# A change to a kernel

A Trainium2 kernel in raw Bass. Each change is traced through the code before it is run; then its result is given, and at the end why.

## The inputs

From the reference program:

~~~python
D_MODEL = 1024
BATCH = 1
SEQ = 256
DEPTH = 2
HEAD_DIM = 64
BRANCH_WIDTH = 512
N_BRANCH = 4
SSM_HEADS = 8
SSM_HEAD_DIM = 64
SSM_INNER = SSM_HEADS * SSM_HEAD_DIM
SSM_GROUPS = 2
SSM_STATE = 128
SSM_CONV = 4
SSM_CHUNK = 256
SSM_CONV_CH = SSM_INNER + 2 * SSM_GROUPS * SSM_STATE
FOX_HEADS = 8
MOBA_HEADS = 8
MOBA_BLOCK = 256
MOBA_TOPK = 3
MOBA_Q_BLOCK = 64
DSA_HEADS = 8
IDX_HEADS = 4
IDX_DIM = 64
DSA_TOPK = 256
Q_BLOCK = 128
ROPE_THETA = 10000.0
FFN_HIDDEN = -(-8 * D_MODEL // (3 * 256)) * 256
EPS = 1e-6
IN_SPLITS = (
    SSM_INNER, SSM_INNER, SSM_GROUPS * SSM_STATE, SSM_GROUPS * SSM_STATE, SSM_HEADS,
    FOX_HEADS * HEAD_DIM, FOX_HEADS * HEAD_DIM, FOX_HEADS * HEAD_DIM, FOX_HEADS,
    MOBA_HEADS * HEAD_DIM, MOBA_HEADS * HEAD_DIM, MOBA_HEADS * HEAD_DIM,
    DSA_HEADS * HEAD_DIM, DSA_HEADS * HEAD_DIM, DSA_HEADS * HEAD_DIM,
    IDX_HEADS * IDX_DIM, IDX_DIM, IDX_HEADS,
)
D_IN = sum(IN_SPLITS)
MEM_LEN = 256
NORM_EPS = 1e-6
def setup_inputs(seed=0):
    out = dict(first_inputs(seed))
    for name, value in second_inputs(seed + 1).items():
        if name != "x":
            out[name + "_2"] = value
    return out
def setup_inputs(seed=0):
    import zlib
    import numpy as np
    out = dict(_drawn_inputs(seed))
    spreads = {}
    factors = {'b_gate': 4.061,
     'mla_norm_q_2': 8.0,
     'mla_norm_kv_2': 5.012,
     'sg_ln_g_2': 3.588,
     'sg_ln_b_2': 8.0,
     'gla_b_gate_2': 5.486,
     'gla_norm_2': 2.746,
     'dn_norm_2': 3.48,
     'norm_xattn_2': 8.0,
     'norm_mem_2': 5.727}
    for name, (base, spread) in spreads.items():
        noise = np.random.default_rng([zlib.crc32(name.encode()), seed]).standard_normal(out[name].shape)
        drawn = base * np.exp(spread * noise) if base else spread * noise
        out[name] = jnp.asarray(drawn.astype(out[name].dtype))
    for name, factor in factors.items():
        out[name] = (out[name] * factor).astype(out[name].dtype)
    return out
~~~

## The kernel

This version passes the check below. Parts that the changes do not touch are left out, as marked.

~~~python
from contextlib import ExitStack
import numpy as np
import concourse.bass as bass
from concourse import mybir
F32 = mybir.dt.float32
F32R = mybir.dt.float32r
BF16 = mybir.dt.bfloat16
I32 = mybir.dt.int32
U32 = mybir.dt.uint32
ALU = mybir.AluOpType
ACT = mybir.ActivationFunctionType
AX_X = mybir.AxisListType.X
P = 128
SEQ = 256
NT = SEQ // P
# ... lines 16 to 25 left out
C_ID, C_U, C_MT, C_MQ, N_CONST = 0, 128, 640, 768, 896
# ... lines 27 to 54 left out
        same = r[:, None] // (2 * b) == r[None, :] // (2 * b)
# ... lines 56 to 64 left out
def column(ap, n):
    return ap.broadcast_to([ap.shape[0], n])
# ... lines 67 to 128 left out
def first_block(nc, ps, x, con, bfc, a):
    with ExitStack() as ctx:
        place = [29056]
        def at(name, shape, dt=F32, offset=None):
            size = int(np.prod(shape[1:])) * (2 if dt == BF16 else 4)
            if offset is None:
                offset = place[0]
                place[0] = (offset + size + 31) // 32 * 32
            return nc.alloc_sbuf_tensor_at("a_" + name, shape, dt, offset=offset)
# ... lines 138 to 142 left out
        ident = con[:, C_ID:C_ID + P]
        ident_bf, maskT_bf, maskQ_bf = (bfc[:, i, :] for i in range(3))
        tri = con[:, C_U:C_U + NT * SEQ].rearrange("p (t l) -> p t l", t=NT)
# ... lines 146 to 158 left out
        xd = at("xd", [P, 2, NT, W1], offset=base + 16512)
        y = at("y", [P, NT, W1], offset=base + 24704)
        base = place[0]
        ys = at("ys", [P, 4, 4, SEQ])
        rl = at("rl", [P, 4, 384], offset=base + 8192)
        hhi, hlo = (at(n, [P, SPLITS, 2 * SEQ], F32R, offset=base + i * 6144) for i, n in enumerate(("hhi", "hlo")))
        base = place[0]
        fq, fk, fv = at("fq", [P, 4, SEQ]), at("fk", [P, 4, SEQ]), at("fv", [P, NT, W1])
        dq, dk, dv = fq, fk, fv
        merged = at("merged", [P, KD, SEQ], offset=base)
        base = place[0]
        mq, mk, mv = at("mq", [P, 4, SEQ]), at("mk", [P, 4, SEQ]), at("mv", [P, NT, W1])
        sc8 = at("sc8", [P, 8, 384], offset=base + 4096)
        ahi, alo = (at(n, [P, 4, SEQ], F32R, offset=base + i * 4096) for i, n in enumerate(("ahi", "alo")))
        gpost2 = at("gpost2", [P, D], offset=base + 8192)
        probs = at("probs", [P, 8, SEQ])
        xm = probs[:, :, :].rearrange("p (t a) b -> p t (a b)", t=NT)
        base = place[0]
        pT = at("pT", [P, 8, SEQ])
        iqf = at("iqf", [P, 4, SEQ], offset=base)
        cb = at("cb", [P, 2, 384], offset=base + 4096)
        bhi, blo = (at(n, [P, 4, SEQ], F32R, offset=base + i * 4096) for i, n in enumerate(("bhi", "blo")))
        base = place[0]
        z = at("z", [P, NT, W1])
        gpost1 = at("gpost1", [P, D], offset=base)
        ffg = at("ffg", [P, 2, 2 * SEQ], offset=base)
        o = z
# ... lines 186 to 197 stand in the diff
        top8 = at("top8", [P, 8])
        nmx, rsum, rinv = at("nmx", [P, 2, 8]), at("rsum", [P, 2, 8]), at("rinv", [P, 8])
        ssq, msq, rstd = (at(n, [P, 5, 4]) for n in ("ssq", "msq", "rstd"))
        nhalf = at("nhalf", [P, 4])
        assert place[0] <= 229344, place[0]
        dst = dict(xbc=xbcp[:, :, 3:SEQ + 3], iqk=iqf, few=iqf[:, 2:4, :],
                   fq=fq, fk=fk, fv=fv, mq=mq, mk=mk, mv=mv, dq=dq, dk=dk, dv=dv, z=z)
        isct = [isc[:, 0:P], isc[:, P:3 * P]]
        pent = [pen[:, 0:P], pen[:, P:3 * P]]
        rlt = [rl[:, :, 0:P], rl[:, :, P:3 * P]]
        con1_in = sem("con1_in")
        par_in, small_in, gpost_in = sem("par_in"), sem("small_in"), sem("gpost_in")
        landed = [sem(f"landed{i}") for i in range(SLOTS)]
        hi_ok, lo_ok = sem("hi_ok"), sem("lo_ok")
        full, turn_ps, free_a, free_v = (sem(n) for n in ("full", "turn_ps", "free_a", "free_v"))
        par_ps, par_ok = sem("par_ps"), sem("par_ok")
        ssq_ok, msq_ok, rstd_ok = sem("ssq_ok"), sem("msq_ok"), sem("rstd_ok")
        xn_ok, x_ok, tr_ps, nhi_ok, nlo_ok = (sem(n) for n in ("xn_ok", "x_ok", "tr_ps", "nhi_ok", "nlo_ok"))
        conv_ok, silu_ok, init_ok = sem("conv_ok"), sem("silu_ok"), sem("init_ok")
        few_ps, spv, spe, rope_ok = (sem(n) for n in ("few_ps", "spv", "spe", "rope_ok"))
        lcat_ok, cum_ps, cum_ok = sem("lcat_ok"), sem("cum_ps"), sem("cum_ok")
        cb_ps, cb_ok, xs_ps, xs_ok = sem("cb_ps"), sem("cb_ok"), sem("xs_ps"), sem("xs_ok")
        dec_ps, dec_ok, sc_ok = sem("dec_ps"), sem("dec_ok"), sem("sc_ok")
        y_ps, y_free, yt_ok, yt_ps, yt_out = sem("y_ps"), sem("y_free"), sem("yt_ok"), sem("yt_ps"), sem("yt_out")
        ix_ps, ix_rl, isc_ok, pen_ok = sem("ix_ps"), sem("ix_rl"), sem("isc_ok"), sem("pen_ok")
        qk_ps, mx_ok, ex_ok, pt_ps = sem("qk_ps"), sem("mx_ok"), sem("ex_ok"), sem("pt_ps")
# ... lines 224 to 272 left out
        L = ps[:, 4:8, :].rearrange("p b (s w) -> p (b s) w", s=2)
# ... lines 274 to 283 left out
        with nc.Fori(0, DEPTH) as l:
            with nc.Block() as block:
                @block.sync
                def _(sp_):
# ... lines 288 to 295 left out
                    for h, (k, c, source) in enumerate(parts):
# ... lines 297 to 304 left out
                        if h == SLOTS - 1:
                            for i, name in enumerate(("dt_bias", "a_log", "d_skip", "fox_fbias")):
                                sp_.dma_start(small[:, i, :], a[name][bass.ds(l, 1)].broadcast_to([P, 8])
                                              ).then_inc(small_in, 16)
                        if h == H_BR:
                            sp_.wait_ge(ot_ps, 6)
                            sp_.dma_start(gpost1[:, :], a["norm_mix_post"][bass.ds(l, 1)].broadcast_to([P, D])
                                          ).then_inc(gpost_in, 16)
                            sp_.dma_start(gpost2[:, :], a["norm_ffn_post"][bass.ds(l, 1)].broadcast_to([P, D])
                                          ).then_inc(gpost_in, 16)
                @block.tensor
                def _(pe):
# ... lines 317 to 325 left out
                    def turned(e):
                        for t in range(NT):
                            pe.wait_ge(xn_ok, 2 * e + t + 1)
                            for k in range(KD):
                                c = (k % 2) * SEQ + t * P
                                mm = T.transpose(ps[:, 4 * e + k // 2, c:c + P], xm[:, t, k * P:(k + 1) * P], ident)
# ... lines 332 to 354 left out
                                    if t:
                                        mid(i)
                                    for k in range(KD):
                                        for j, (w, x_) in enumerate(triple(i)):
                                            mm = T.matmul(b[:, t * size:(t + 1) * size], x_[:, k, t * P:(t + 1) * P],
                                                          w[:, k, c:c + size], start=k == 0 and j == 0,
                                                          stop=k == KD - 1 and j == 2)
                                        between(i, t, k)
                            mm.then_inc(full, 1)
                    def turn(name, at_, n):
                        src = H_FEW if (name, at_) == ("iqk", 2) else \
                            [j for j in range(N_IN1) if any(p[3:] == (name, at_) for p in IN1[j][2])][0]
                        b = bank(("turn", name, at_))
                        pe.wait_ge(*freed[unit["in", src, 0]])
                        T.matmul(b[:, 0:n * SEQ], rot, dst[name][:, at_:at_ + n, :], start=True, stop=True
                                 ).then_inc(turn_ps, 1)
                    def gate(g):
                        pe.wait_ge(lo_ok, H_GATE + g + 1)
                        b = bank(("gate", g))
                        block_of(b[:, 0:SEQ], H_GATE + g, 0, False, 0)
                        mid(H_GATE + g)
                        block_of(b[:, SEQ:2 * SEQ], H_GATE + g, P, False, 1).then_inc(full, 1)
                    def few_turn():
                        pe.wait_ge(*freed[unit["in", H_FEW, 0]])
                        for t in range(NT):
                            mm = T.transpose(ps[:, 2, t * P:(t + 1) * P], iqf[:, 3, t * P:(t + 1) * P], ident)
                        mm.then_inc(few_ps, 1)
# ... lines 382 to 392 stand in the diff
                        pe.wait_ge(silu_ok, 1)
                        for g in range(2):
                            T.matmul(ps[:, 2 + g, 0:SEQ], xbc[:, 4 + g, 0:P], xbc[:, 6 + g, :], start=True, stop=True)
                            mm = T.matmul(ps[:, 2 + g, SEQ:384], xbc[:, 4 + g, P:SEQ], xbc[:, 6 + g, P:SEQ],
                                          start=True, stop=True)
                        mm.then_inc(cb_ps, 1)
                        for t in range(NT):
                            for b in range(4):
                                mm = T.transpose(ps[:, 4 + t, b * P:(b + 1) * P], xbc[:, b, t * P:(t + 1) * P], ident)
                        mm.then_inc(xs_ps, 1)
                    def decay(r, j):
                        if r == 0:
# ... lines 405 to 415 stand in the diff
                        pe.wait_ge(rope_ok, 2)
                        base = 64 * (h % 2)
                        T.matmul(ps[:, 4 + 2 * (h % 2), (h // 2) * P:(h // 2 + 1) * P],
                                 iqf[base:base + 64, h // 2, 0:P], iqf[base:base + 64, 2, 0:P], start=True, stop=True)
                        T.matmul(ps[:, 5 + 2 * (h % 2), (h // 2) * SEQ:(h // 2 + 1) * SEQ],
                                 iqf[base:base + 64, h // 2, P:SEQ], iqf[base:base + 64, 2, :],
                                 start=True, stop=True).then_inc(ix_ps, 1)
                    def scan_out():
                        pe.wait_ge(cb_ok, 1)
                        pe.wait_ge(sc_ok, 2)
                        for t in range(NT):
                            for h in range(8):
                                for s in range(t + 1):
                                    c = (t * P) if s == 0 else SEQ
                                    mm = T.matmul(ps[:, 2 + t, h * 64:(h + 1) * 64], sc8[:, h, c:c + P],
                                                  xd[:, 0, s, h * 64:(h + 1) * 64], start=s == 0, stop=s == t)
                        mm.then_inc(y_ps, 1)
                    def y_turn(t):
                        pe.wait_ge(yt_ok, 1)
                        if t:
                            pe.wait_ge(yt_out, t)
                        for b in range(4):
                            mm = T.transpose(ps[:, 3, b * P:(b + 1) * P], y[:, t, b * P:(b + 1) * P], ident)
                        mm.then_inc(yt_ps, 1)
                    def qk(n, s):
                        q, k, _, _ = ATT[n // 2]
                        qt = n % 2
                        w = P * (qt + 1)
                        if s == 0:
                            if n == 0:
                                pe.wait_ge(ix_rl, 1)
                                pe.wait_ge(*freed[unit["in", 13, 0]])
                            else:
                                pe.wait_ge(pt_a, n)
                                pe.wait_ge(pt_v, n)
                            if n == 2:
                                pe.wait_ge(rope_ok, 6)
                            if n == 4:
                                pe.wait_ge(rope_ok, 10)
                            if n >= 4:
                                pe.wait_ge(pen_ok, n - 3)
                        h = head(s)
                        base, blk = 64 * (h % 2), h // 2
# ... lines 459 to 468 stand in the diff
                        if s % 4 == 3:
                            mm.then_inc(qk_ps, 1)
                    def p_turn(n):
                        pe.wait_ge(ex_ok, 2 * n + 2)
                        for s in range(8):
                            for kt in range(n % 2 + 1):
                                mm = T.transpose(L[:, s, kt * P:(kt + 1) * P], probs[:, s, kt * P:(kt + 1) * P], ident)
                        mm.then_inc(pt_ps, 1)
                    def pv(n):
                        pe.wait_ge(pt_a, n + 1)
                        pe.wait_ge(pt_v, n + 1)
                        if n == 0:
                            pe.wait_ge(y_free, 1)
                        else:
                            pe.wait_ge(o_ok, n)
                        if n == 2:
                            pe.wait_ge(*freed[unit["in", 19, 0]])
                        if n == 4:
                            pe.wait_ge(*freed[unit["in", 25, 0]])
                        v = ATT[n // 2][2]
                        for s in range(8):
                            h = head(s)
                            for kt in range(n % 2 + 1):
                                mm = T.matmul(ps[:, 2, h * 64:(h + 1) * 64], pT[:, s, kt * P:(kt + 1) * P],
                                              v[:, kt, h * 64:(h + 1) * 64], start=kt == 0, stop=kt == n % 2)
                        mm.then_inc(o_ps, 1)
                    def o_turn(n):
# ... lines 496 to 500 left out
                        for b in range(4):
                            mm = T.transpose(ps[:, 3, b * P:(b + 1) * P], o[:, n % 2, b * P:(b + 1) * P], ident)
                        mm.then_inc(ot_ps, 1)
                    pe.wait_ge(par_in, 96)
                    T.transpose(ps[:, 4, 0:NPAR1], par[:, :], ident[0:NPAR1, 0:NPAR1]).then_inc(par_ps, 1)
# ... lines 506 to 610 left out
                def _(act):
# ... lines 612 to 666 left out
                    def exps(n, half):
# ... lines 668 to 675 left out
                        for s in range(4 * half, 4 * half + 4):
                            ins = S.activation(probs[:, s, 0:w], L[:, s, 0:w], ACT.Exp,
                                               bias=nmx[:, n % 2, s:s + 1], accum_out=rsum[:, n % 2, s:s + 1])
                        ins.then_inc(ex_ok, 1)
                    def p_out(n):
# ... lines 681 to 686 left out
                        S.copy(pT[:, 0:4, 0:w], L[:, 0:4, 0:w]).then_inc(pt_a, 1)
# ... lines 688 to 708 left out
                    for i in range(H_BR):
# ... lines 710 to 727 left out
                        if i == 8:
# ... lines 729 to 731 left out
                            S.activation(asg[:, 0:8], small[:, 1, :], ACT.Exp).then_inc(spe, 1)
# ... lines 733 to 806 left out
                def _(dve):
                    V = nc.vector
                    n_chain = [0]
                    def link(ins):
                        n_chain[0] += 1
                        ins.then_inc(dch, 1)
                        dve.wait_ge(dch, n_chain[0])
                    def lo(h):
                        dve.wait_ge(hi_ok, h + 1)
                        V.tensor_tensor(part(wlo, h), part(ring, h), part(whi, h).bitcast(F32), ALU.subtract
# ... lines 817 to 836 left out
                    def turned(e, gain):
                        for k in range(KD):
                            dve.wait_ge(nhi_ok, KD * e + k // 2 * 2 + 2)
                            ins = V.scalar_tensor_tensor(
                                nlo[:, k, :], ps[:, 4 * e + k // 2, (k % 2) * SEQ:(k % 2 + 1) * SEQ],
                                parT[:, gain + k:gain + k + 1], nhi[:, k, :].bitcast(F32), ALU.mult, ALU.subtract)
# ... lines 843 to 855 left out
                            else:
                                link(ins)
                    spt = sp[:, 5, :].rearrange("p (t c) -> p t c", t=NT)
                    def softplus_1():
                        dve.wait_ge(few_ps, 1)
                        dve.wait_ge(small_in, 64)
                        few = ps[:, 2, 0:SEQ].rearrange("p (t c) -> p t c", t=NT)
                        V.tensor_scalar(iw[:, :, :], few[:, :, C_IW:C_IW + 4], 0.5, None, ALU.mult)
                        v3 = sp[:, 0, :].rearrange("p (t c) -> p t c", t=NT)
                        V.tensor_tensor(v3[:, :, 0:8], few[:, :, C_DT:C_DT + 8],
                                        small[:, 0:1, :].broadcast_to([P, NT, 8]), ALU.add)
                        link(V.tensor_tensor(v3[:, :, 8:16], few[:, :, C_FF:C_FF + 8],
                                             small[:, 3:4, :].broadcast_to([P, NT, 8]), ALU.add))
                        link(V.tensor_scalar(v3[:, :, 8:16], v3[:, :, 8:16], -1.0, None, ALU.mult))
                        V.scalar_tensor_tensor(sp[:, 1, :], sp[:, 0, :], -1.0, sp[:, 0, :], ALU.mult, ALU.max
                                               ).then_inc(spv, 1)
                    def softplus_2():
                        dve.wait_ge(spe, 1)
                        ins = V.tensor_scalar(sp[:, 3, :], sp[:, 2, :], 1.0, None, ALU.add)
                        ins.then_inc(spv, 1)
                    def softplus_3():
                        dve.wait_ge(spv, 2)
                        dve.wait_ge(spe, 3)
                        link(V.tensor_scalar(sp[:, 1, :], sp[:, 3, :], -1.0, None, ALU.add))
                        link(V.tensor_tensor(sp[:, 1, :], sp[:, 2, :], sp[:, 1, :], ALU.subtract))
                        link(V.reciprocal(sp[:, 5, :], sp[:, 3, :]))
                        link(V.tensor_tensor(sp[:, 1, :], sp[:, 1, :], sp[:, 5, :], ALU.mult))
# ... lines 883 to 890 stand in the diff
                        r = turns.index(("turn", name, at_))
                        dve.wait_ge(turn_ps, r + 1)
                        if r:
                            dve.wait_ge(rope_ok, r)
                        V.tensor_tensor(rt[:, 0:n, :], ps[:, u % 2, 0:n * SEQ].rearrange("p (a b) -> p a b", a=n),
                                        sin.unsqueeze(1).broadcast_to([P, n, SEQ]), ALU.mult).then_inc(free_v, 1)
                        link(V.tensor_tensor(t, t, cos.unsqueeze(1).broadcast_to([P, n, SEQ]), ALU.mult))
# ... lines 898 to 904 stand in the diff
                        dve.wait_ge(xs_ps, 1)
                        xs = ps[:, 4:6, :].rearrange("p t (h c) -> p t h c", h=8)
                        xdt = xd[:, 0, :, :].rearrange("p t (h c) -> p t h c", h=8)
                        xsk = xd[:, 1, :, :].rearrange("p t (h c) -> p t h c", h=8)
                        for t in range(NT):
                            V.tensor_tensor(xdt[:, t], xs[:, t],
                                            spt[:, t, 0:8].unsqueeze(2).broadcast_to([P, 8, 64]), ALU.mult)
                            ins = V.tensor_tensor(xsk[:, t], xs[:, t],
                                                  small[:, 2, :].unsqueeze(2).broadcast_to([P, 8, 64]), ALU.mult)
                        ins.then_inc(xs_ok, 1)
                    def scores(r):
                        dve.wait_ge(cb_ok, 1)
                        dve.wait_ge(dec_ok, 4 * r + 4)
                        V.tensor_tensor(sc8[:, 4 * r:4 * r + 4, :], sc8[:, 4 * r:4 * r + 4, :],
                                        cb[:, r:r + 1, :].broadcast_to([P, 4, 384]), ALU.mult).then_inc(sc_ok, 1)
                    def y_sum():
                        dve.wait_ge(y_ps, 1)
                        dve.wait_ge(xs_ok, 1)
                        V.tensor_tensor(y[:, :, :], ps[:, 2:4, :], xd[:, 1, :, :], ALU.add).then_inc(y_free, 1)
                    def y_gated():
                        dve.wait_ge(y_free, 1)
                        dve.wait_ge(silu_ok, 2)
                        link(V.tensor_tensor(y[:, :, :], y[:, :, :], z[:, :, :], ALU.mult))
                        link(V.tensor_tensor(xd[:, 1, :, :], y[:, :, :], y[:, :, :], ALU.mult))
                        link(V.tensor_reduce(ssq[:, 1, :], xd[:, 1, :, :].rearrange("p t (g c) -> p (t g) c", g=2),
                                             AX_X, ALU.add))
                        mean_square(1, 0, 4, 256)
                    def y_normed():
                        dve.wait_ge(rstd_ok, 3)
                        y4 = y[:, :, :].rearrange("p t (g c) -> p (t g) c", g=2)
                        V.tensor_tensor(y4, y4, rstd[:, 1, :].unsqueeze(2).broadcast_to([P, 4, 256]), ALU.mult
                                        ).then_inc(yt_ok, 1)
                    def maxima(n, half):
# ... lines 938 to 942 left out
                        V.tensor_reduce(nmx[:, n % 2, a:b], L[:, a:b, 0:w], AX_X, ALU.max, negate=True
                                        ).then_inc(mx_ok, 1)
                    def p_out(n):
# ... lines 946 to 949 left out
                        V.tensor_copy(pT[:, 4:8, 0:w], L[:, 4:8, 0:w]).then_inc(pt_v, 1)
                    def o_norm(n):
# ... lines 952 to 956 left out
                        V.tensor_tensor(o[:, n % 2, :].rearrange("p (b a c) -> p b a c", a=2, c=64),
                                        ps[:, 2, :].rearrange("p (b a c) -> p b a c", a=2, c=64),
                                        rinv[:, :].rearrange("p (a b) -> p b a", a=2).unsqueeze(3)
                                        .broadcast_to([P, 4, 2, 64]), ALU.mult).then_inc(o_ok, 1)
# ... lines 961 to 979 left out
                        V.tensor_scalar(pent[t], isct[t], -2e38, NEG, ALU.is_gt, ALU.mult).then_inc(pen_ok, 1)
                    def branch_lo(n):
                        dve.wait_ge(yh_ok, n + 1)
                        hi_, lo_ = ybuf[n % 2]
                        V.tensor_tensor(lo_[:, :, :], ys[:, n, :, :], hi_[:, :, :].bitcast(F32), ALU.subtract
                                        ).then_inc(yl_ok, 1)
                    def gated(i):
                        n, m = i // 4, i % 4
                        if m == 0 and n < 2:
                            dve.wait_ge(sig_ok, n + 1)
                        elif m == 0:
                            dve.wait_ge(*freed[unit["gate", 4 * n + 3]])
                        dve.wait_ge(pr_ps, i + 1)
                        src = ps[:, 4 + i % 4, :].rearrange("p (b c) -> p b c", b=2)
                        gt = gates[:, 8 * n + 2 * m:8 * n + 2 * m + 2, :]
                        out = merged[:, 2 * m:2 * m + 2, :]
                        if n == 0:
                            V.tensor_tensor(out, src, gt, ALU.mult).then_inc(pr_free, 1)
                            return
                        if i > 4:
                            dve.wait_ge(mg_ok, i - 4)
                        V.tensor_tensor(rt[:, :, :], src, gt, ALU.mult).then_inc(pr_free, 1)
                        dve.wait_ge(pr_free, i + 1)
                        V.tensor_tensor(out, out, rt[:, :, :], ALU.add).then_inc(mg_ok, 1)
                    def merged_lo(m):
                        dve.wait_ge(mh_ok, m + 1)
# ... lines 1006 to 1012 stand in the diff
                    dve.wait_ge(par_ps, 1)
                    V.tensor_copy(parT[:, :], ps[:, 4, 0:NPAR1]).then_inc(par_ok, 1)
                    lo(0)
                    dve.wait_ge(par_ok, 1)
                    turned(0, PGM)
                    for i in range(H_BR):
                        for n in range(6):
                            if i == Q_STEP[n] + 1:
                                maxima(n, 1)
                            if i == Q_STEP[n] + 2:
                                p_out(n)
                            if i == Q_STEP[n] + 3:
                                o_norm(n)
                        lo(i + 1)
                        if 1 <= i <= 4:
                            convolve(2 * i - 2)
                            convolve(2 * i - 1)
                        if i == 6:
                            softplus_1()
                        if i == 9:
                            softplus_2()
                            softplus_3()
                        if i == 11:
                            cumulated()
                        if i == 12:
                            state_inputs()
# ... lines 1039 to 1093 left out
                    for i in range(H_FIN + 1, H_END):
# ... lines 1095 to 1105 left out
                        if 0 <= q < KH1 // 2:
                            dve.wait_ge(hh_ok, q + 1)
                            V.tensor_tensor(hidden_of(hlo, q), hid[:, 2 * q:2 * q + 2, :],
                                            hidden_of(hhi, q).bitcast(F32), ALU.subtract).then_inc(hs_ok, 1)
# ... lines 1110 to 1144 left out
def second_block(nc, ps, x, con, bfc, a):
    with ExitStack() as ctx:
# ... lines 1147 to 1158 left out
        ident = con[:, C_ID:C_ID + P]
        ident_bf, maskT_bf, maskQ_bf = (bfc[:, i, :] for i in range(3))
        tri = con[:, C_U:C_U + NT * SEQ].rearrange("p (t l) -> p t l", t=NT)
        upper = con[:, C_U:C_U + P]
        ones = column(con[:, C_U + P - 1:C_U + P], P)
# ... lines 1164 to 1183 left out
        lcat = sb("lcat", [P, NT, 132])
# ... lines 1185 to 1320 left out
        L = ps[:, 4:8, :].rearrange("p b (s w) -> p (b s) w", s=2)
        def system(t, h):
            return (h % 2) * 4 + t * 2 + h // 2
        with nc.Block() as block:
            @block.sync
            def _(sp_):
                sp_.dma_start(con2[:, :], a["constants_2"]).then_inc(con_in, 16)
                sp_.dma_start(pos[64:96, :], a["positions_2"].broadcast_to([32, SEQ])).then_inc(con_in, 16)
# ... lines 1329 to 1332 left out
                def link(ins):
                    n_chain[0] += 1
                    ins.then_inc(dch, 1)
                    dve.wait_ge(dch, n_chain[0])
# ... lines 1337 to 1360 left out
        with nc.Fori(0, DEPTH) as l:
            with nc.Block() as block:
                @block.sync
                def _(sp_):
# ... lines 1365 to 1378 left out
                    for w, (k, c, sources) in enumerate(chunks):
# ... lines 1380 to 1384 left out
                        if w == 0:
                            for i, name in enumerate(("dn_dt_bias_2", "dn_a_log_2")):
                                sp_.dma_start(small[:, i, :], a[name][bass.ds(l, 1)].broadcast_to([P, 4])
                                              ).then_inc(small_in, 16)
                            for i, name in enumerate(("gla_norm_2", "dn_norm_2")):
                                sp_.dma_start(hgain[:, i, :], a[name][bass.ds(l, 1)].broadcast_to([P, 64])
                                              ).then_inc(small_in, 16)
                            for i, name in enumerate(("sg_ln_g_2", "sg_ln_b_2")):
                                sp_.dma_start(lnp[:, i, :], a[name][bass.ds(l, 1)].broadcast_to([P, W2])
# ... lines 1394 to 1405 left out
                def _(pe):
# ... lines 1407 to 1413 left out
                    def transposed(u0, n):
                        pe.wait_ge(xn_ok, n)
                        for k in range(KD):
# ... lines 1417 to 1420 left out
                            for t in range(NT):
                                mm = T.transpose(b[:, (k % 2) * SEQ + t * P:(k % 2) * SEQ + (t + 1) * P],
                                                 xm[:, t, k * P:(k + 1) * P], ident)
# ... lines 1424 to 1462 left out
                    def b_turn(n):
                        pe.wait_ge(bt_in, n + 1)
                        for b in range(2):
                            for t in range(NT):
                                mm = T.transpose(ps[:, 3, b * SEQ + t * P:b * SEQ + (t + 1) * P],
                                                 ob[:, t, b * P:(b + 1) * P], ident)
                        mm.then_inc(bt_ps, 1)
                    pe.wait_ge(par_in, 144)
                    T.transpose(ps[:, 2, 0:NPAR2], par[:, :], ident[0:NPAR2, 0:NPAR2]).then_inc(par_ps, 1)
                    for g in range(4):
                        mm = T.transpose(ps[:, 3, g * P:(g + 1) * P], sgw[:, g, :], ident)
# ... lines 1474 to 1480 left out
                    for t in range(NT):
                        for b in range(2):
                            T.transpose(ps[:, 2, b * SEQ + t * P:b * SEQ + (t + 1) * P], cq[:, t, b * P:(b + 1) * P],
                                        ident)
                        mm = T.transpose(ps[:, 3, t * P:(t + 1) * P], ckv[:, t, :], ident)
# ... lines 1486 to 1507 left out
                    for s in range(8):
                        t, h = s // 4, s % 4
                        w = P * (t + 1)
                        T.matmul(L[:, s, 0:w], qT[:, h, t * P:(t + 1) * P], kT[:, h, 0:w], start=True, stop=False)
                        mm = T.matmul(L[:, s, w - P:w], ident_bf, maskQ_bf, start=False, stop=True)
# ... lines 1513 to 1515 left out
                    for s in range(8):
                        for k in range(s // 4 + 1):
                            mm = T.transpose(L[:, s, k * P:(k + 1) * P], probs[:, s, k * P:(k + 1) * P], ident)
# ... lines 1519 to 1552 left out
                    for t in range(NT):
                        T.matmul(ps[:, 3, 0:SEQ], lcat[:, t, 0:P], tri[:, t, :], start=t == 0, stop=t == NT - 1)
                    for t in range(NT):
                        T.matmul(ps[:, 2, 4 * t:4 * t + 4], upper, lcat[:, t, P:P + 4], start=True, stop=True)
                    T.matmul(ps[:, 2, 8:12], ones, lcat[:, 0, P:P + 4], start=True, stop=True).then_inc(cum_ps, 1)
# ... lines 1558 to 1590 left out
                    for t in range(NT):
                        for h in range(4):
                            s = system(t, h)
                            out = ps[:, 4 + s // 4, (s % 4) * P:(s % 4 + 1) * P]
                            T.matmul(out, column(lcat[:, t, P + h:P + h + 1], P), upper, start=True, stop=False)
                            T.matmul(out, ident_bf, maskT_bf, start=False, stop=True)
                            mm = T.matmul(ps[:, 6 + s // 4, (s % 4) * P:(s % 4 + 1) * P], column(beta[:, t, h:h + 1], P),
                                          ident, start=True, stop=True)
# ... lines 1599 to 1603 left out
                    for t in range(NT):
                        for b in range(2):
                            T.transpose(ps[:, 2, t * W2 + b * P:t * W2 + (b + 1) * P], dnc[:, 4 + b, t * P:(t + 1) * P],
                                        ident)
                    pe.wait_ge(bt_ok, 3)
                    for b in range(2):
                        mm = T.transpose(ps[:, 3, b * P:(b + 1) * P], dnc[:, 2 + b, 0:P], ident)
# ... lines 1611 to 1712 left out
                    for s in range(8):
                        t, h = s // 4, s % 4
                        for k in range(2):
                            mm = T.matmul(L[:, s, :], xq[:, 2 * h + k, t * P:(t + 1) * P], xk[:, 2 * h + k, :],
# ... lines 1717 to 1719 left out
                    for s in range(8):
                        for k in range(2):
                            mm = T.transpose(L[:, s, k * P:(k + 1) * P], probs[:, s, k * P:(k + 1) * P], ident)
# ... lines 1723 to 1725 left out
                    for b in range(8):
                        for t in range(NT):
                            for k in range(2):
                                mm = T.matmul(L[:, b, t * P:(t + 1) * P], xv[:, k, b * P:(b + 1) * P],
# ... lines 1730 to 1766 left out
                def _(act):
# ... lines 1768 to 1812 left out
                    def p_out(n):
                        act.wait_ge(pt_ps, n + 1)
                        if n:
                            mark(pt_a, A.copy(pT[:, 0:4, :], L[:, 0:4, :]))
                        else:
                            mark(pt_a, A.copy(pT[:, 0:4, 0:P], L[:, 0:4, 0:P]))
# ... lines 1819 to 1831 left out
                    A.activation(qT[:, 0:4, :], L[0:MLA_D, 0:4, :], ACT.Copy, scale=MLA_D ** -0.5)
                    A.copy(kT[0:64, :, :], L[0:64, 4:8, :])
# ... lines 1834 to 1841 left out
                    for s in range(8):
                        w = P * (s // 4 + 1)
                        i = A.activation(probs[:, s, 0:w], L[:, s, 0:w], ACT.Exp, bias=nmx[:, s:s + 1],
# ... lines 1845 to 1911 left out
                    for s in range(8):
                        i = A.activation(probs[:, s, :], L[:, s, :], ACT.Exp, bias=nmx[:, s:s + 1],
# ... lines 1914 to 1917 left out
                    mark(xo_ok, A.copy(oT[:, :, :], L[:, :, :]))
# ... lines 1919 to 1949 left out
                def _(dve):
# ... lines 1951 to 1953 left out
                    def link(ins):
                        n_chain[0] += 1
                        ins.then_inc(dch, 1)
                        dve.wait_ge(dch, n_chain[0])
# ... lines 1958 to 1972 left out
                    def maxima(n):
                        dve.wait_ge(qk_ps, n + 1)
                        if n:
                            mark(mx_ok, V.tensor_reduce(nmx[:, :], L[:, :, :], AX_X, ALU.max, negate=True))
                        else:
                            link(V.tensor_reduce(nmx[:, 0:4], L[:, 0:4, 0:P], AX_X, ALU.max, negate=True))
                            mark(mx_ok, V.tensor_reduce(nmx[:, 4:8], L[:, 4:8, :], AX_X, ALU.max, negate=True))
                    def p_out(n):
                        dve.wait_ge(pt_ps, n + 1)
                        mark(pt_v, V.tensor_copy(pT[:, 4:8, :], L[:, 4:8, :]))
                    def heads(t):
                        return t.rearrange("p t (h c) -> p (t h) c", c=64)
                    def head_norm(e, gate_, gain):
# ... lines 1986 to 1988 left out
                        link(V.tensor_tensor(heads(ob[:, :, :]), heads(ob[:, :, :]),
                                             rstd[:, e, :].unsqueeze(2).broadcast_to([P, 8, 64]), ALU.mult))
                        link(V.tensor_tensor(heads(gate_), heads(gate_),
                                             hgain[:, gain:gain + 1, :].broadcast_to([P, 8, 64]), ALU.mult))
# ... lines 1993 to 1996 left out
                    mark(par_ok, V.tensor_tensor(wsT[:, :, :], ps[:, 3, :].rearrange("p (g i) -> p g i", g=4),
                                                 upper.unsqueeze(1).broadcast_to([P, 4, P]), ALU.mult))
# ... lines 1999 to 2027 left out
                    link(V.tensor_tensor(t5, turn, trig[64:96, 1:2, :].broadcast_to([32, 5, SEQ]), ALU.mult))
                    link(V.tensor_tensor(qT[64:96, :, :], qT[64:96, :, :],
                                         trig[64:96, 0:1, :].broadcast_to([32, 5, SEQ]), ALU.mult))
                    link(V.tensor_tensor(qT[64:96, :, :], qT[64:96, :, :], t5, ALU.add))
                    mark(rope_ok, V.tensor_copy(kT[64:96, :, :], qT[64:96, 4:5, :].broadcast_to([32, 4, SEQ])))
# ... lines 2033 to 2038 left out
                    mark(bt_in, V.tensor_tensor(heads(ob[:, :, :]), ps[:, 2, :].rearrange("p (s c) -> p s c", c=64),
                                                rinv[:, :].unsqueeze(2).broadcast_to([P, 8, 64]), ALU.mult))
# ... lines 2041 to 2045 left out
                    link(V.tensor_tensor(v3[:, :, P:P + 4], dab[:, :, 0:4], small[:, 0:1, :].broadcast_to([P, NT, 4]),
# ... lines 2047 to 2051 left out
                    link(V.tensor_tensor(sv, sv, mean[:, :].unsqueeze(2).broadcast_to([P, NT, W2]), ALU.subtract))
# ... lines 2053 to 2058 left out
                    mark(ln_ok, V.tensor_tensor(sv, sv, lnp[:, 1:2, :].broadcast_to([P, NT, W2]), ALU.add))
# ... lines 2060 to 2066 left out
                    link(V.tensor_tensor(spb[:, 1, :], spb[:, 2, :], spb[:, 1, :], ALU.subtract))
# ... lines 2068 to 2072 left out
                    link(V.tensor_tensor(lcat[:, :, P:P + 4], r3[:, :, P:P + 4],
                                         asc[:, :].unsqueeze(1).broadcast_to([P, NT, 4]), ALU.mult))
                    mark(lc_ok, V.tensor_scalar(lcat[:, :, 0:P], r3[:, :, 0:P], -1.0 / 16.0, None, ALU.mult))
                    dve.wait_ge(mix_ps, 1)
                    dve.wait_ge(bt_ps, 1)
                    for t in range(NT):
                        link(V.tensor_tensor(tq[:, t, :].rearrange("p (g c) -> p g c", c=64),
                                             ps[:, 3, t * W2:(t + 1) * W2].rearrange("p (g c) -> p g c", c=64),
                                             parT[:, QS:QS + 4].unsqueeze(2).broadcast_to([P, 4, 64]), ALU.add))
                    mark(bt_in, V.tensor_tensor(ob[:, :, :], tq[:, :, :], uv[:, :, 0:W2], ALU.mult))
                    dve.wait_ge(l2_ps, 1)
                    mark(l2_in, V.tensor_scalar(l2r, L[:, 0:4, :], EPS, None, ALU.add))
# ... lines 2085 to 2087 left out
                    for n, b in enumerate((P,) + SUBL):
                        v = gcum[:, :].rearrange("p (n w) -> p n w", w=2 * b)
                        link(V.tensor_tensor(ed[:, n, :].rearrange("p (n w) -> p n w", w=2 * b), v,
                                             v[:, :, b - 1:b].broadcast_to([P, P // b, 2 * b]), ALU.subtract))
# ... lines 2092 to 2094 left out
                    mark(eg_in, V.tensor_tensor(egam[:, 2, :], gam[:, 2, :], gam[:, 0, :], ALU.subtract))
# ... lines 2096 to 2100 left out
                    link(V.tensor_tensor(qe, ed, gqk[:, 0:1, :].broadcast_to([P, 8, SEQ]), ALU.mult))
                    mark(lev_ok, V.tensor_tensor(ke, ed, gqk[:, 1:2, :].broadcast_to([P, 8, SEQ]), ALU.mult))
                    link(V.memset(SaT[:, :, :, :], 0.0))
                    for r in range(4):
                        dve.wait_ge(sa_ps, r + 1)
                        for i in range(2):
                            n = 2 * r + i
                            m = lmask[:, n, :].bitcast(U32).unsqueeze(1).unsqueeze(1).broadcast_to([P, 4, NT, P])
# ... lines 2109 to 2125 left out
                    link(V.tensor_tensor(heads(rv), ps[:, 2, :].rearrange("p (s c) -> p s c", c=64),
                                         beta[:, :, :].rearrange("p t h -> p (t h)").unsqueeze(2)
                                         .broadcast_to([P, 8, 64]), ALU.mult))
                    mark(tk_ok, V.tensor_tensor(kd.rearrange("p (h c) -> p h c", c=64),
                                                ps[:, 3, 0:W2].rearrange("p (h c) -> p h c", c=64),
                                                egam[:, 2, :].unsqueeze(2).broadcast_to([P, 4, 64]), ALU.mult))
# ... lines 2132 to 2134 left out
                    eye = ident.unsqueeze(1).broadcast_to([P, 8, P])
                    link(V.tensor_copy(X, eye))
                    link(V.tensor_copy(XT, eye))
                    for lv in range(7):
                        for p in range(2):
# ... lines 2140 to 2142 left out
                            mark(lm_ok, V.tensor_tensor(LTm[:, s, :], LT[:, s, :],
                                                        lmask[:, 6 - lv:7 - lv, :].broadcast_to([P, 4, P]), ALU.mult))
                        for p in range(2):
                            dve.wait_ge(zz_ps, 2 * lv + p + 1)
                            for i, m in enumerate((X, XT)):
                                v = m[:, 4 * p:4 * p + 4, :]
                                ins = V.tensor_tensor(v, v, ps[:, 4 + 2 * p + i, :].rearrange("p (s i) -> p s i", s=4),
                                                      ALU.subtract)
# ... lines 2151 to 2161 left out
                    def per_head(v):
                        return v.rearrange("p (b a) -> p b a", b=2).unsqueeze(3).broadcast_to([P, 2, 2, 64])
                    link(V.tensor_tensor(rinv[:, 0:4], beta[:, 1, :], egam[:, 1, :], ALU.mult))
                    link(V.tensor_tensor(by_head(tq[:, 0, :]), kS, per_head(rinv[:, 0:4]), ALU.mult))
                    mark(r1_ok, V.tensor_tensor(rv[:, 1, :], rv[:, 1, :], tq[:, 0, :], ALU.subtract))
# ... lines 2167 to 2198 left out
                    mark(pn_ok, V.tensor_tensor(probs[:, :, :], probs[:, :, :],
                                                rinv[:, :].unsqueeze(2).broadcast_to([P, 8, SEQ]), ALU.mult))
                    p_out(1)
                    residual(1)
                    def split(h):
                        dve.wait_ge(hi_ok, h + 1)
                        if h >= N_UP:
                            i = h - N_UP
                            V.tensor_tensor(hidden_of(hlo, i), hid[:, 2 * i:2 * i + 2, :],
                                            hidden_of(hhi, i).bitcast(F32), ALU.subtract)
                        mark(lo_ok, V.tensor_tensor(half_of(wlo, h), half_source(h), half_of(whi, h).bitcast(F32),
                                                    ALU.subtract))
# ... lines 2211 to 2213 left out
                    for k in range(KD):
                        dve.wait_ge(free, U_X7 + k // 2 + 1)
                        i = V.scalar_tensor_tensor(nlo[:, k, :], ps[:, (U_X7 + k // 2) % 2,
                                                                    (k % 2) * SEQ:(k % 2 + 1) * SEQ],
                                                   parT[:, QL + k:QL + k + 1], nhi[:, k, :].bitcast(F32),
                                                   ALU.mult, ALU.subtract)
# ... lines 2220 to 2270 left out
def build(nc, a, y):
    with ExitStack() as ctx:
        ps = ctx.enter_context(nc.psum_tensor("ps", [P, 8, 512], F32))
        x = ctx.enter_context(nc.sbuf_tensor("x", [P, NT, D], F32))
        con = ctx.enter_context(nc.sbuf_tensor("con", [P, N_CONST], F32))
# ... lines 2276 to 2322 left out
~~~

## The check

Each version is built for the chip and then run in the instruction-level simulator with its race detector on. The run must end, and the outputs must be finite and agree with the reference within bounds. A version can fail by a data race, a semaphore race, a deadlock, NaN or inf, wrong values, a read of memory that it has not written, or a refusal by the build. The simulator fills memory that was never written with NaN and refuses most reads of bytes that still belong to an earlier tile.

## Change 1, to the kernel above

~~~diff
--- before.py
+++ after.py
@@ -186,12 +186,12 @@
         rt = at("rt", [P, 2, SEQ])
         par, parT = at("par", [NPAR1, P]), at("parT", [P, NPAR1])
         small = at("small", [P, 4, 8])
-        nident = at("nident", [16, 16])
+        sel, nsel = at("sel", [48, 16], F32R), at("nsel", [48, 16], F32R)
         iw = at("iw", [P, NT, 4])
         sp = at("sp", [P, 6, NT * 16])
-        lcat = at("lcat", [P, NT, 16])
+        lcat = at("lcat", [P, NT, 48])
         asg = at("asg", [P, 16])
-        cumT = at("cumT", [16, SEQ])
+        cumS = at("cumS", [48, SEQ], F32R)
         ncum = at("ncum", [P, NT, 16])
         isc = at("isc", [P, 384])
         pen = at("pen", [P, 384], BF16)
@@ -382,11 +382,11 @@
                     def cumulate():
                         pe.wait_ge(lcat_ok, 1)
                         for t in range(NT):
-                            T.matmul(ps[0:16, 2, 0:SEQ], lcat[:, t, :], tri[:, t, :], start=t == 0, stop=t == NT - 1)
+                            T.matmul(ps[0:48, 2, 0:SEQ], lcat[:, t, :], tri[:, t, :], start=t == 0, stop=t == NT - 1)
                         for t in range(NT):
                             for u in range(t + 1):
                                 mm = T.matmul(ps[:, 3, t * 16:(t + 1) * 16], tri[:, u, t * P:(t + 1) * P],
-                                              lcat[:, u, :], start=u == 0, stop=u == t)
+                                              lcat[:, u, 0:16], start=u == 0, stop=u == t)
                         mm.then_inc(cum_ps, 1)
                     def state_scores():
                         pe.wait_ge(cum_ok, 1)
@@ -405,11 +405,11 @@
                             pe.wait_ge(xs_ok, 1)
                         else:
                             pe.wait_ge(dec_ok, j + 1)
-                        pick = column(ident[0:16, 4 * r + j:4 * r + j + 1], P)
+                        pick = column(sel[:, 4 * r + j:4 * r + j + 1], P)
                         b = ps[:, 4 + j, :]
-                        T.matmul(b[:, 0:SEQ], pick, cumT[:, :], start=True, stop=False)
+                        T.matmul(b[:, 0:SEQ], pick, cumS[:, :], start=True, stop=False)
                         T.matmul(b[:, 0:P], ident_bf, maskT_bf, start=False, stop=True)
-                        T.matmul(b[:, SEQ:384], pick, cumT[:, P:SEQ], start=True, stop=False)
+                        T.matmul(b[:, SEQ:384], pick, cumS[:, P:SEQ], start=True, stop=False)
                         T.matmul(b[:, SEQ:384], ident_bf, maskT_bf, start=False, stop=True).then_inc(dec_ps, 1)
                     def index_scores(h):
                         pe.wait_ge(dec_ok, 8)
@@ -459,10 +459,10 @@
                         T.matmul(L[:, s, 0:w], q[base:base + 64, blk, qt * P:(qt + 1) * P],
                                  k[base:base + 64, blk, 0:w], start=True, stop=False)
                         if n < 2:
-                            T.matmul(L[:, s, 0:w], column(nident[:, 8 + h:9 + h], P), cumT[:, 0:w],
+                            T.matmul(L[:, s, 0:w], column(nsel[:, 8 + h:9 + h], P), cumS[:, 0:w],
                                      start=False, stop=False)
-                            T.matmul(L[:, s, 0:w], cumT[:, qt * P:(qt + 1) * P],
-                                     column(ident[0:16, 8 + h:9 + h], w), start=False, stop=False)
+                            T.matmul(L[:, s, 0:w], cumS[:, qt * P:(qt + 1) * P],
+                                     column(sel[:, 8 + h:9 + h], w), start=False, stop=False)
                         if n >= 4:
                             T.matmul(L[:, s, 0:w], ident_bf, pent[qt], start=False, stop=False)
                         mm = T.matmul(L[:, s, w - P:w], ident_bf, maskQ_bf, start=False, stop=True)
@@ -883,8 +883,10 @@
                         link(V.tensor_tensor(sp[:, 4, :], sp[:, 4, :], sp[:, 1, :], ALU.add))
                         V.tensor_scalar(asg[:, 0:8], asg[:, 0:8], -1.0, None, ALU.mult)
                         link(V.scalar_tensor_tensor(sp[:, 5, :], sp[:, 0, :], 0.0, sp[:, 4, :], ALU.max, ALU.add))
-                        V.tensor_tensor(lcat[:, :, :], spt, asg[:, :].unsqueeze(1).broadcast_to([P, NT, 16]), ALU.mult
-                                        ).then_inc(lcat_ok, 1)
+                        for c in (0, 32):
+                            ins = V.tensor_tensor(lcat[:, :, c:c + 16], spt,
+                                                  asg[:, :].unsqueeze(1).broadcast_to([P, NT, 16]), ALU.mult)
+                        ins.then_inc(lcat_ok, 1)
                     def rope(name, at_, n):
                         u = unit["turn", name, at_]
                         t = dst[name][:, at_:at_ + n, :]
@@ -898,7 +900,8 @@
                         V.tensor_tensor(t, t, rt[:, 0:n, :], ALU.add).then_inc(rope_ok, 1)
                     def cumulated():
                         dve.wait_ge(cum_ps, 1)
-                        V.tensor_copy(cumT[:, :], ps[0:16, 2, 0:SEQ])
+                        link(V.tensor_copy(cumS[:, :], ps[0:48, 2, 0:SEQ]))
+                        V.tensor_tensor(cumS[32:48, :], ps[32:48, 2, 0:SEQ], cumS[32:48, :].bitcast(F32), ALU.subtract)
                         V.tensor_scalar(ncum[:, :, :], ps[:, 3, 0:32].rearrange("p (t c) -> p t c", t=NT), -1.0, None,
                                         ALU.mult).then_inc(cum_ok, 1)
                     def state_inputs():
@@ -1006,7 +1009,10 @@
                         V.tensor_tensor(nlo[:, 2 * m:2 * m + 2, :], merged[:, 2 * m:2 * m + 2, :],
                                         nhi[:, 2 * m:2 * m + 2, :].bitcast(F32), ALU.subtract).then_inc(ml_ok, 1)
                     V.memset(nhalf[:, :], -0.5)
-                    V.tensor_scalar(nident[:, :], ident[0:16, 0:16], -1.0, None, ALU.mult)
+                    for out, sign in ((sel, 1.0), (nsel, -1.0)):
+                        V.tensor_scalar(out[0:32, :], ident[0:32, 0:16], sign, None, ALU.mult)
+                        V.tensor_scalar(out[32:48, :], ident[32:48, 32:48], sign, None, ALU.mult)
+                    V.memset(lcat[:, :, 16:32], 0.0)
                     V.memset(asg[:, 8:16], -1.0).then_inc(init_ok, 1)
                     norm_in(0, 1, 1)
                     V.memset(xbcp[:, :, 0:3], 0.0).then_inc(init_ok, 1)
~~~

### Trace

1. Hunks in order.
- Allocation: `nident` [16,16] becomes `sel`, `nsel` [48,16] F32R; `lcat` widens to [P,NT,48]; `cumT` [16,SEQ] becomes `cumS` [48,SEQ] F32R.
- `cumulate`: bank 2 output grows to partitions 0:48; the bank 3 matmuls read `lcat[:, u, 0:16]`.
- `decay`: stationary is `column(sel[...], P)`, moving is `cumS`; banks 4..7.
- `qk` (n<2): stationary `column(nsel...)` with moving `cumS`; then stationary `cumS` with moving `column(sel[:, 8+h:9+h], w)`.
- `softplus_3`: two writes of `lcat`, columns 0:16 and 32:48; `lcat_ok` on the last.
- `cumulated`: linked copy into `cumS`, then an in-place subtract on partitions 32:48; `cum_ok` unchanged.
- DVE preamble: four writes of `sel`/`nsel`, one memset of `lcat[:, :, 16:32]`.

2. Space. `sel`+`nsel` take 128 B against 64 B, `lcat` 384 B against 128 B, `cumS` 1024 B as before. Growth is 320 B. The total against `assert place[0] <= 229344` cannot be formed, since lines 146 to 158 are left out.

3. Does every byte read have a writer under its name?
- `lcat`: 0:16 and 32:48 in `softplus_3`, 16:32 by the memset, for both t. The first matmul reads all 48 columns as its stationary operand, giving M=48, which matches `ps[0:48, 2, 0:SEQ]`.
- `sel`: `out[0:32, :]` and `out[32:48, :]` cover all 48 partitions, 16 columns; `nsel` likewise.
- `cumS`: the copy covers [0:48, 0:256], from PSUM partitions 0:48 that `cumulate` wrote with `start=t == 0`.
All reads land on written bytes.

4. Values. PSUM rows 0:16 hold cum, rows 16:32 zero, rows 32:48 cum again. The copy stores hi = round(cum) in rows 0:16 and 32:48 and zero in 16:32. The subtract turns rows 32:48 into cum − hi = lo. `sel[0:32]` = `ident[0:32, 0:16]` is the identity over rows 0:16 and zero in 16:32; `sel[32:48]` = `ident[32:48, 32:48]` is a 16×16 identity. Column c therefore picks rows c and 32+c: hi[c] + lo[c] ≈ cum[c]. For `decay` r=0,j=0 c=0; r=1,j=3 c=7. For `qk` c=8+h, up to 15, inside 16 columns. The third `qk` matmul gives out[q,k] = Σ_p cumS[p, qt·128+q]·sel[p, 8+h] = cum[8+h, q], the old quantity. Signs match: `nsel` is −`sel` as `nident` was −ident. The arithmetic is preserved to the residual of the split.

5. Bank 3 matmuls. t=0: u=0; t=1: u=0,1. Moving `lcat[:, u, 0:16]` is 16 columns for a 16-column output, same data as before. Closed.

6. PSUM bank 2, partitions 32:48, is newly written by `cumulate`. The last earlier user is `few_turn` (columns 0:256, all partitions), read in `softplus_1`. Those reads are retired by a `link` before `lcat_ok`, and `pe.wait_ge(lcat_ok, 1)` precedes the write. The later overwrite by `state_scores` follows `pe.wait_ge(cum_ok, 1)`. The subtract that reads `ps[32:48, 2]` is issued before the instruction carrying `cum_ok`, the same position the old `cumT` copy held. `start=True` clears bits in quadrants 0 and 1 of bank 2, where no other group is open.

7. DVE read-after-write in `cumulated`. The subtract reads `cumS[32:48]` just written by the copy. The Trainium skill, "VectorE: DVE Perf Modes", warns that consecutive DVE ops need a semaphore for this; `link(V.tensor_copy(cumS...))` increments `dch` and waits on it. The subtract has one PSUM input and one SBUF input, so neither the two-PSUM-input case nor the two-quadrant SBUF hang arises. All operands start at partition 32.

8. Ordering of PE reads of `cumS`, `sel`, `nsel`. `decay(0, j)` waits `xs_ok` ≥ 1, raised by a later DVE instruction than the subtract, with many linked instructions after the `sel` writes. `qk` comes after PE has passed `cum_ok` in `state_scores`. The `dch` waits of later links retire the preamble writes on DVE before `lcat_ok`, `cum_ok` and `xs_ok` fire. The two `lcat` writes touch disjoint columns; the first has no increment, and the FIFO queue puts it before the one that raises `lcat_ok`, as with the four writes under `xs_ok`.

9. Second layer (l=1). The preamble rewrites `sel`, `nsel`, `lcat[:, :, 16:32]`, which PE read in layer 0. These sit in a new `nc.Block()`; the loop tail is left out (lines 1110 to 1144). The write of `nident` held this position against the same `qk` readers, and `decay` and `cumulate` precede `qk` on PE, whose matmuls complete in order. The extra `link` shifts the `dch` count by one; `n_chain` tracks it at trace time, and the reset between trips is in the left-out lines.

10. Operand legality of float32r.
- Producers: DVE writes F32R tensors, as `wlo`, `hlo`, `alo` are already written; `.bitcast(F32)` on the read follows `nhi[...].bitcast(F32)`. `sel`, `nsel`, `cumS` are all produced by DVE into F32R, and both operands of each changed matmul in `decay` and `qk` are F32R. The memset target `lcat` is plain F32.
- Shapes: K=48 from partition 0; outputs span 128 partitions; N is 256, 128, or w=128/256, all even; PSUM starts are 0, 256 and L slot starts.
- New forms: a float32r stationary with step 0 (`column(sel..., P)`), and a float32r moving operand with step 0 (`column(sel[:, 8+h:9+h], w)`), starting at column 8+h, odd for half the heads. Starts are 4-byte aligned, meeting the element rule of the Trainium skill, "SBUF — State Buffer". Whether float32r matmuls restrict zero steps or K=48, the Trainium skill does not say. This question stays open; no printed line shows a refusal.

11. Accumulation flags. In `decay`, `b[:, SEQ:384]` with `start=True` follows the closed group in columns 0:256 of that bank; unchanged. In `qk` the float32r matmuls accumulate onto a group begun by the q·k matmul, all 128 partitions; K=48 rows at row 0 after a q·k at base 64 replaces K=16 rows at row 0 into the same bank, so a row-tile switch existed and only its height changes from one 32-row group to two, still within partitions 0:64.

12. Weighing. No race, unwritten read, count mismatch or wrong index was found, and the hi+lo split reproduces cum. The riskiest new data access is the in-place subtract on `cumS[32:48, :]`, closed by `link(V.tensor_copy(cumS[:, :], ps[0:48, 2, 0:SEQ]))`; the widened `lcat` read is closed by `V.memset(lcat[:, :, 16:32], 0.0)`. The remaining risk, ranked first, is a build refusal of the zero-step float32r operands, then the 320 B of space. Neither follows from the printed lines, so the version is expected to pass.

Verdict before the run: it passes the check (chance of passing: 62 in 100).

### Result

The version failed with a data race.

~~~text
PsumBankConflict: PSUM bank conflict (core 0): PE WRITE(ps) and the earlier PE WRITE(ps) both use PSUM bank 6, partitions 0-31, and nothing orders them: the earlier instruction is PE instruction #967 and engine PE is only synchronized with PE instructions through #920. PSUM collision: two Tensor Engine matmuls from different row tiles (stationary operands at SBUF partitions 64 and 0, tiling mode 64x128) write the same PSUM bank quadrant (partitions 0-127 and 0-127) without ordering. The PE array runs different row tiles of one tiling mode concurrently; on trn2 this is NRT error 1004 (PSUM_COLLISION) at 4 or more fp32 columns per matmul and silently wrong sums at 1-2 columns.
Prior Instruction I-1775 :  PE Matmult out=[dt.float32@ps_set+3072:[[4096, 128], [1, 128]]] in=[dt.float32@a_fk_92_set+65536:[[1024, 64], [1, 128]], dt.float32@a_fq_91_set+65536:[[1024, 64], [1, 128]]] start_tensor_calc=True stop_tensor_calc=False tile_size=(64, 128) tile_position=(64, 0) 
Current Instruction I-1776 :  PE Matmult out=[dt.float32@ps_set+3072:[[4096, 128], [1, 128]]] in=[dt.float32r@a_cumS_121_set:[[256, 48], [1, 128]], dt.float32r@a_nsel_116_set+9:[[16, 48], [0, 128]]] start_tensor_calc=False stop_tensor_calc=False tile_size=(64, 128) tile_position=(0, 0) 
~~~

## Trying a fix

Step 11 of the trace named the place but took the switch of row tiles as safe. In the message, `qk` #967 writes bank 6 with K=64 at partition 64, tile (64, 0) of mode 64x128. The next matmul reads `nsel` and `cumS` with K=48: also mode 64x128, at tile (0, 0).

~~~diff
--- before.py
+++ after.py
@@ -187,10 +187,10 @@
         par, parT = at("par", [NPAR1, P]), at("parT", [P, NPAR1])
         small = at("small", [P, 4, 8])
-        sel, nsel = at("sel", [48, 16], F32R), at("nsel", [48, 16], F32R)
+        sel, nsel = at("sel", [96, 16], F32R), at("nsel", [96, 16], F32R)
         iw = at("iw", [P, NT, 4])
         sp = at("sp", [P, 6, NT * 16])
         lcat = at("lcat", [P, NT, 48])
         asg = at("asg", [P, 16])
-        cumS = at("cumS", [48, SEQ], F32R)
+        cumS = at("cumS", [96, SEQ], F32R)
         ncum = at("ncum", [P, NT, 16])
         isc = at("isc", [P, 384])
@@ -901,5 +901,5 @@
                     def cumulated():
                         dve.wait_ge(cum_ps, 1)
-                        link(V.tensor_copy(cumS[:, :], ps[0:48, 2, 0:SEQ]))
+                        link(V.tensor_copy(cumS[0:48, :], ps[0:48, 2, 0:SEQ]))
                         V.tensor_tensor(cumS[32:48, :], ps[32:48, 2, 0:SEQ], cumS[32:48, :].bitcast(F32), ALU.subtract)
                         V.tensor_scalar(ncum[:, :, :], ps[:, 3, 0:32].rearrange("p (t c) -> p t c", t=NT), -1.0, None,
@@ -1012,5 +1012,7 @@
                     for out, sign in ((sel, 1.0), (nsel, -1.0)):
                         V.tensor_scalar(out[0:32, :], ident[0:32, 0:16], sign, None, ALU.mult)
-                        V.tensor_scalar(out[32:48, :], ident[32:48, 32:48], sign, None, ALU.mult)
+                        V.tensor_scalar(out[32:64, :], ident[32:64, 32:48], sign, None, ALU.mult)
+                        V.tensor_scalar(out[64:96, :], ident[64:96, 0:16], sign, None, ALU.mult)
+                    V.tensor_copy(cumS[:, :], column(ident[0:96, P - 1:P], SEQ))
                     V.memset(lcat[:, :, 16:32], 0.0)
                     V.memset(asg[:, 8:16], -1.0).then_inc(init_ok, 1)
~~~

K=96 needs a 128-row tile, so the cum matmuls run in the mode of the `ident_bf` matmuls that already follow `q·k` safely for n in 2 and 3. Rows 48:96 add zero: `sel` and `nsel` are zero there, and column 127 of `ident` zeroes `cumS`. Bytes per partition do not grow. The zeroing must be retired before the copy in `cumulated`; the links between cover it. Left open: later float32r faults and value bounds. Chance of passing: 80 in 100.

The patched version passed the check.

The run confirms that the conflict is gone and that no second fault stood behind it; the patched version was not run on a chip. The patch cures the fault: both operands of the changed matmuls have 96 rows, too many for a 64-row tile. The hi and lo split and float32r stay. `decay` takes the same height. No other printed place needs mending. That K=96 gets a 128-row tile is inferred from the pass.

## Why change 1 failed

The deciding rule is in the message and in the Trainium skill, "PSUM — Partial Sum Buffer": two matmuls from different row tiles of one tiling mode may not write one bank and quadrant at the same time. Such writes raise error 1004 from 4 fp32 columns up. These write 128 columns, so the fault is one that a chip would meet.

Before the change the K=16 matmul was likely protected by a smaller tile size, hence another mode; no run prints this.

The trace in hindsight. Step 11 reached the failing pair and dismissed it: "a row-tile switch existed and only its height changes from one 32-row group to two, still within partitions 0:64". It assumed that the old K=16 matmul's safety carried over, without asking what that safety rested on. The height is the deciding fact, because it gives the changed matmul the tile size of its neighbour.

Step 10 listed "K=48 from partition 0" without turning it into a tile size. Step 6 miscounts the newly written partitions of bank 2: the old output was `ps[0:16, 2, 0:SEQ]`, so they are 16:48, not 32:48; this slip has no part in the failure.

Step 12 found "No race" and expected a pass, and that conclusion is false. Its first-ranked risk, a refusal of zero-step float32r operands, did not occur: the patched version keeps those operands and builds. The 320 B in step 2 and the hi+lo arithmetic in step 4 recount correctly.

To carry over. When a change alters the contraction size K or the start partition of a matmul, work out its row-tile size and start partition and compare them with the neighbouring matmuls into the same PSUM bank and quadrant. Two different row tiles of one tiling mode need a semaphore wait or an explicit drain between them or separate banks or quadrants, or the changed matmul must use the same row tile or leave that mode.
